# A change to a kernel

A Trainium2 kernel in raw Bass. Each change is traced through the code before it is run; then its result is given, and at the end why.

## The inputs

From the reference program:

~~~python
D_MODEL = 1024
BATCH = 1
SEQ = 256
DEPTH = 2
CHUNK = 64
PLE_DIM = 256
EPS = 1e-6
N_EVEN = (DEPTH + 1) // 2
N_ODD = DEPTH // 2
MIX_WIDTH = D_MODEL
A_HEADS = 8
A_HEAD_DIM = MIX_WIDTH // 2 // A_HEADS
A_WIDTH = A_HEADS * A_HEAD_DIM
GMLP_BLOCK = 128
B_WIDTH = MIX_WIDTH - A_WIDTH
CONV_W = 3
AB_IN = 2 * A_WIDTH + 3 * B_WIDTH
C_HEAD_DIM = 128
C_HEADS = D_MODEL // C_HEAD_DIM
C_WIDTH = C_HEADS * C_HEAD_DIM
D_FF = ((8 * D_MODEL // 3 + 127) // 128) * 128
N_EXPERTS = 8
TOP_K = 2
E_FF = 7 * D_MODEL // 2
kernel_name = "hybrid_gmlp_shortconv_hgrn2_moe_trunk"
_drawn_inputs = setup_inputs
def setup_inputs(seed: int = 0) -> dict:
    key = jax.random.key(seed)
    ks = iter(jax.random.split(key, 32))
    f32 = jnp.float32
    def nrm(shape, scale):
        return jax.random.normal(next(ks), shape, f32) * scale
    return {
        "x": nrm((BATCH, SEQ, D_MODEL), 1.0),
        "p": nrm((DEPTH, BATCH, SEQ, PLE_DIM), 1.0),
        "norm_g": 1.0 + nrm((DEPTH, 4, D_MODEL), 0.1),
        "w_in_ab": nrm((N_EVEN, D_MODEL, AB_IN), D_MODEL ** -0.5),
        "a_ln_g": 1.0 + nrm((N_EVEN, A_WIDTH), 0.1),
        "a_ln_b": nrm((N_EVEN, A_WIDTH), 0.1),
        "a_ws": nrm((N_EVEN, A_HEADS, GMLP_BLOCK, GMLP_BLOCK), GMLP_BLOCK ** -0.5),
        "a_bs": 1.0 + nrm((N_EVEN, A_HEADS, GMLP_BLOCK), 0.1),
        "b_conv": nrm((N_EVEN, CONV_W, B_WIDTH), CONV_W ** -0.5),
        "w_out_ab": nrm((N_EVEN, MIX_WIDTH, D_MODEL), MIX_WIDTH ** -0.5),
        "ffn_w_gu": nrm((N_EVEN, D_MODEL, 2 * D_FF), D_MODEL ** -0.5),
        "ffn_w_down": nrm((N_EVEN, D_FF, D_MODEL), D_FF ** -0.5),
        "w_in_c": nrm((N_ODD, D_MODEL, 4 * C_WIDTH), D_MODEL ** -0.5),
        "lb_param": nrm((DEPTH, C_WIDTH), 0.5),
        "c_onorm_g": 1.0 + nrm((N_ODD, C_WIDTH), 0.1),
        "w_out_c": nrm((N_ODD, C_WIDTH, D_MODEL), C_WIDTH ** -0.5),
        "w_router": nrm((N_ODD, D_MODEL, N_EXPERTS), D_MODEL ** -0.5),
        "b_router": nrm((N_ODD, N_EXPERTS), 0.01),
        "e_w_gu": nrm((N_ODD, N_EXPERTS, D_MODEL, 2 * E_FF), D_MODEL ** -0.5),
        "e_w_down": nrm((N_ODD, N_EXPERTS, E_FF, D_MODEL), E_FF ** -0.5),
        "ple_w_proj": nrm((DEPTH, PLE_DIM, D_MODEL), PLE_DIM ** -0.5),
        "ple_w_gate": nrm((DEPTH, D_MODEL, D_MODEL), D_MODEL ** -0.5),
    }
def setup_inputs(seed=0):
    import zlib
    import numpy as np
    out = dict(_drawn_inputs(seed))
    spreads = {}
    factors = {}
    for name, (base, spread) in spreads.items():
        noise = np.random.default_rng([zlib.crc32(name.encode()), seed]).standard_normal(out[name].shape)
        drawn = base * np.exp(spread * noise) if base else spread * noise
        out[name] = __import__('jax').numpy.asarray(drawn.astype(out[name].dtype))
    for name, factor in factors.items():
        out[name] = (out[name] * factor).astype(out[name].dtype)
    return out
~~~

## The kernel

This version passes the check below. Parts that the changes do not touch are left out, as marked.

~~~python
from contextlib import ExitStack
import concourse.bass as bass
from concourse import mybir
ALU = mybir.AluOpType
ACT = mybir.ActivationFunctionType
AXX = mybir.AxisListType.X
F32 = mybir.dt.float32
F32R = mybir.dt.float32r
BF16 = mybir.dt.bfloat16
I32 = mybir.dt.int32
U8 = mybir.dt.uint8
P = 128
RING = 6
RAW = 3
GW = 2048
HW = GW // 2
N = 512
EPS = 1e-6
V_N00, V_N02, V_N10, V_N12, V_LB0, V_LB1, V_ABS, V_CONV, V_COLS = 0, 8, 16, 24, 32, 40, 48, 56, 68
def trunk(nc, x_d, pT_d, columns_d, norm_g, w_in_ab, a_ln_g, a_ln_b, wsT_d, w_out_ab, ffn_w_gu,
          ffn_w_down, w_in_c, c_onorm_g, w_out_c, w_router, b_router, e_w_gu, e_w_down,
          ple_w_proj, ple_w_gate, out_d):
    _, SEQ, D = x_d.shape
    T = SEQ // P
    KT = D // P
    HK = KT // 2
    FF = ffn_w_down.shape[1]
    FB = FF // 256
    E = e_w_down.shape[1]
    EF = e_w_down.shape[2]
    EU = EF // N
    ITEM = 6 * EU
    XTRA = T * P * 2 // (P + 1)
    ITEMS = E + XTRA
# ... lines 35 to 40 left out
    G_PLE0 = G_FFN + 3 * FB
    G_INC = G_PLE0 + 5
    G_OUTC = G_INC + 16
    G_MOE = G_OUTC + 4
    assert G_MOE % RING == 0 and ITEM % RING == 0 and G_MOE % RAW == 0
    with ExitStack() as ctx:
# ... lines 47 to 51 left out
        w_hi = sb("w_hi", [P, RING, GW], F32R)
        w_lo = sb("w_lo", [P, RING, GW], F32R)
        x = sb("x", [P, T, D])
        xn = sb("xn", [P, T, D])
        xT_hi = sb("xT_hi", [P, KT, SEQ], F32R)
        xT_lo = sb("xT_lo", [P, KT, SEQ], F32R)
        gain = sb("gain", [P, D])
        hT_hi = sb("hT_hi", [P, N], F32R)
        hT_lo = sb("hT_lo", [P, N], F32R)
# ... lines 61 to 63 left out
        before = sb("before", [P, P])
        iota_c = sb("iota_c", [P, P])
        seg = sb("seg", [P, 7, P], U8)
        zeros = sb("zeros", [P, N], BF16)
        junk = sb("junk", [P, T * D], BF16)
        vcol = sb("vcol", [P, V_COLS])
        wr_split = sb("wr_split", [P, KT, 2 * E], F32R)
# ... lines 71 to 80 left out
        PS = ctx.enter_context(nc.psum_tensor("PS", [P, 8, N], F32))
        def area(k, n=1):
            return SC[:, 1024 * k:1024 * (k + n)]
        wr = SC[:, 1024:1024 + KT * E].rearrange("p (k e) -> p k e", k=KT)
# ... lines 85 to 98 left out
        pT_split = ((xT_hi[:, HK:KT, P:2 * P], xT_lo[:, HK:KT, P:2 * P]),
                    (xT_hi[:, HK:KT, 0:P], xT_lo[:, HK:KT, 0:P]))
        sg = junk[:, :].bitcast(F32)[:, 0:N]
        hh = junk[:, :].bitcast(F32)[:, N:2 * N]
        pT_in = SC[:, 4 * 1024 + 512:5 * 1024]
        embeds = (area(6, 2).rearrange("p (t c n) -> p t c n", t=T, c=2),
# ... lines 105 to 122 left out
        ybuf = nc.dram_tensor("ybuf", [ROWS + P, D], F32).ap()
        xbuf = nc.dram_tensor("xbuf", [SEQ, D], F32).ap()
        spare = seg[:, :, :].rearrange("p k n -> p (k n)").bitcast(F32)
# ... lines 126 to 132 left out
        ye_hi, ye_lo = xT_hi[:, :, P:2 * P], xT_lo[:, :, P:2 * P]
        sel = SC[:, 4 * 1024:4 * 1024 + T * P].rearrange("p (t c) -> p t c", t=T)
        x_full = [sem(f"x_full{t}") for t in range(T)]
        raw_full = [(sem(f"raw_full{i}a"), sem(f"raw_full{i}b")) for i in range(RING)]
        hi_done, lo_done, used = sem("hi_done"), sem("lo_done"), sem("used")
# ... lines 138 to 142 left out
        xT_psum, xT_act, xT_ready = sem("xT_psum"), sem("xT_act"), sem("xT_ready")
# ... lines 144 to 146 left out
        x_ready, y_half = sem("x_ready"), sem("y_half")
# ... lines 148 to 152 left out
        silu_done, h_ready, cur_step = sem("silu_done"), sem("h_ready"), sem("cur_step")
        hT_psum, hT_act, hT_ready = sem("hT_psum"), sem("hT_act"), sem("hT_ready")
        pT_act, pT_ready = sem("pT_act"), sem("pT_ready")
        gate_act = sem("gate_act")
# ... lines 157 to 174 left out
        stored = sem("stored")
        more_raw = [area(k, 2) for k in (2, 5, 7)]
        def raw_slot(g):
            return g % RAW if g < G_MOE else g % RING
        def raw_part(g, s):
            k = raw_slot(g)
            return raw[:, k, s * HW:(s + 1) * HW] if k < RAW else more_raw[k - RAW][:, s * HW:(s + 1) * HW]
        def raw_count(g, turns):
            if g < G_MOE:
                return turns * (16 * RING // RAW) + 16 * (g // RAW + 1)
            return turns * 16 + 16 * ((g - G_MOE) // RING + 1 + (G_MOE // RAW if g % RING < RAW else 0))
        def tile_bank(t, final):
            return 4 - 3 * t if final else 4 + 2 * t
        embed_banks = ((0, 1, 2, 3), (0, 3, 6, 7))
        Y_OUT, Y_FFN, Y_PLE0, Y_OUTC, Y_MOE, Y_PLE1 = 0, 2, 5, 7, 9, 10
        ROOT = D ** -0.5
        assert ROOT == 2.0 ** -5
        def o_bank(t):
            return 4 + 2 * t
        def level_bank(n):
# ... lines 195 to 200 stand in the diff
            return lbc[:, 2, 6 + t:7 + t]
        block = ctx.enter_context(nc.Block())
        @block.sync
        def _(sp):
            def load(g, src, turns=0, first=False):
                back = RAW if g < G_MOE or first else RING
                for s in range(2):
                    part = slice(s * HW, (s + 1) * HW)
                    if g >= RAW:
                        sp.wait_ge(lo_done, turns * 2 * RING + (2 * (g - back) + s + 1))
                    sp.dma_start(raw_part(g, s), src[:, part]).then_inc(raw_full[raw_slot(g)][s], 16)
            sp.dma_start(x[:, 0, :], x_d[0, 0:P, :]).then_inc(x_full[0], 16)
            sp.dma_start(vcol[:, :], columns_d).then_inc(columns_full, 16)
            g = G_AB
            for c in (1, 2, 3, 4, 0):
                for h in range(2):
                    load(g, w_in_ab[2 * c + h])
                    if g == G_AB + 1:
                        sp.dma_start(x[:, 1, :], x_d[0, P:2 * P, :]).then_inc(x_full[1], 16)
# ... lines 220 to 230 left out
            with sp.Fori(0, (FB - 1) // 2) as it:
# ... lines 232 to 234 left out
            load_down(G_PLE0 - 1, FB - 1)
# ... lines 236 to 252 left out
            def unit_gu(g, e, u, turns, first=False):
                for q in range(4):
                    if first and q == RAW:
                        sp.wait_ge(o_ready, T)
                    src = e_w_gu[bass.ds(e, 1), bass.ds(u * 4 + q, 1), :, :]
                    load(g + q, src.rearrange("e g p n -> p (e g n)"), turns, first and q < RAW)
            def unit_down(g, e, u, turns):
                for j in range(2):
                    src = dn[bass.ds(e, 1), bass.ds(u * (N * D) + j * 256 * D, 256 * D)]
                    load(g + j, src.rearrange("e (p m) -> p (e m)", p=P), turns)
            def load_item(i, e, following):
                with sp.Fori(0, EU - 1) as u:
                    unit_gu(G_MOE + 4, e, u + 1, i * EU + u)
                    unit_down(G_MOE + 8, e, u, i * EU + u)
                if following is not None:
                    unit_gu(G_MOE + ITEM - 2, following, 0, i * EU)
                    unit_down(G_MOE + ITEM + 2, e, EU - 1, i * EU)
                else:
                    unit_down(G_MOE + ITEM - 2, e, EU - 1, i * EU)
                    load_proj(1, G_MOE + ITEM, i * EU)
            unit_gu(G_MOE, 0, 0, 0, True)
            sp.wait_ge(x_ready, x_count(3, T - 1, 1))
            with sp.Fori(0, E - 1) as i:
                load_item(i, i, i + 1)
            sp.wait_ge(table_ready, 1)
            last_item = sp.value_load(itab[0:1, 0:1], min_val=E - 1, max_val=ITEMS - 1)
            with sp.If(last_item > E - 1):
                with sp.Fori(E - 1, last_item) as i:
                    e = sp.value_load(itab[0:1, bass.ds(i - (E - 2), 1)], min_val=0, max_val=E - 1)
                    following = sp.value_load(itab[0:1, bass.ds(i - (E - 3), 1)], min_val=0, max_val=E - 1)
                    load_item(i, e, following)
# ... lines 284 to 295 stand in the diff
            def step(ins):
                count[0] += 1
                ins.then_inc(pool_step, 1)
                pool.wait_ge(pool_step, count[0])
            step(pool.memset(ident[:, :], 0.0))
            step(pool.affine_select(out=ident[:, :], in_=ident[:, :], compare_op=ALU.not_equal, fill=1.0, base=0,
                                    pattern=[[-1, P]], channel_multiplier=1))
            step(pool.memset(ones[:, :], 1.0))
            step(pool.affine_select(out=before[:, :], in_=ones[:, :], compare_op=ALU.is_gt, fill=0.0, base=0,
                                    pattern=[[1, P]], channel_multiplier=-1))
            pool.memset(zeros[:, :], 0.0).then_inc(consts, 1)
            pool.iota(iota_c[:, :].bitcast(I32), pattern=[[1, P]], base=0, channel_multiplier=0).then_inc(seg_in, 1)
            pool.iota(rt[:, 0:P].bitcast(I32), pattern=[[0, P]], base=0, channel_multiplier=1).then_inc(seg_in, 1)
            pool.wait_ge(lo_done, 2)
            pool.dma_start(wr[:, :, :], w_router).then_inc(router_full, 16)
            pool.dma_start(br[:, :], b_router[0:1, :].broadcast_to([P, E])).then_inc(router_full, 16)
            pool.dma_start(wsT, wsT_d).then_inc(ws_full, 16)
# ... lines 313 to 315 left out
            for n, v in enumerate(gains):
                if n:
                    pool.wait_ge(gain_free, n)
                pool.dma_start(gain[:, :], v.broadcast_to([P, D])).then_inc(gain_full, 16)
                if n == 2:
                    pool.dma_start(ybuf[0:ROWS, :].rearrange("(p a) (b c) -> p (a b) c", p=P, c=N // 2),
                                   zeros[:, :].bitcast(F32).unsqueeze(1).broadcast_to(
                                       [P, ROWS // P * D // (N // 2), N // 2])).then_inc(rows_zero, 16)
# ... lines 324 to 327 left out
            pool.wait_ge(x_ready, x_count(3, T - 1, 1))
# ... lines 329 to 334 left out
            last_item = pool.value_load(itab[0:1, 0:1], min_val=E - 1, max_val=ITEMS - 1)
# ... lines 336 to 341 left out
            with pool.Fori(0, last_item) as i:
# ... lines 343 to 347 left out
            write_rows(last_item)
            pool.wait_ge(rows_written, last_item * 16 + 16)
            pool.wait_ge(gat_done, last_item * 2 + 2)
# ... lines 351 to 354 left out
        def _(pe):
            def split_matmul(out, a_hi, a_lo, b_hi, b_lo, start, stop):
                pe.matmul(out, a_hi, b_hi, start=start, stop=False, skip_group_check=True)
                pe.matmul(out, a_lo, b_hi, start=False, stop=False, skip_group_check=True)
                return pe.matmul(out, a_hi, b_lo, start=False, stop=stop, skip_group_check=True)
            banks_of = ((0, 1), (2, 3), (4, 5), (6, 7), (4, 6), (5, 7), (4, 1), (5, 2))
            OUT, OUT_FINAL = 4, 6
            def part(g, s, t, pair, h, first, last):
                for j in (2 * s, 2 * s + 1):
                    r = slice(j * N, (j + 1) * N)
                    tok = slice(t * P, (t + 1) * P)
                    m = split_matmul(PS[:, banks_of[pair][t], :], xT_hi[:, HK * h + j, tok], xT_lo[:, HK * h + j, tok],
                                     w_hi[:, g % RING, r], w_lo[:, g % RING, r],
                                     first and j == 0, last and j == HK - 1)
                return m
            def half_granule(g, pair, h, first, last, turns=0):
                for s in range(2):
                    pe.wait_ge(lo_done, turns * 2 * RING + (2 * g + s + 1))
                    for t in range(T):
                        m = part(g, s, t, pair, h, first, last)
                    m.then_inc(used, 1)
            def seg(g, pair, h, t, first, last, ready=None, closing=False, turns=0):
                if ready is not None:
                    pe.wait_ge(xT_ready, 2 * (ready + t) + h + 1)
                for s in range(2):
                    if t == 0:
                        pe.wait_ge(lo_done, turns * 2 * RING + (2 * g + s + 1))
                    m = part(g, s, t, pair, h, first, last)
                    if t == T - 1:
                        m.then_inc(used, 1)
                if closing and t == 0:
                    m.then_inc(y_half, 1)
                return m
            def tile_by_tile(granules, ready, turn=(), closing=False, turns=0):
                for t in range(T):
                    for g, pair, h, first, last in granules:
                        if g == granules[-1][0] and t < len(turn):
                            turn[t]()
                        seg(g, pair, h, t, first, last, ready, closing and last, turns)
            def turn_half(src, t, b, final=False):
                for j in range(HK):
                    kt = HK * b + j
                    m = pe.transpose(PS[:, tile_bank(t, final) + b, j * P:(j + 1) * P], src[:, t, kt * P:(kt + 1) * P],
                                     ident[:, :])
                m.then_inc(xT_psum, 1)
            def turn_x(stage, t, final=False):
                for b in range(2):
                    pe.wait_ge(x_ready, x_count(stage, t, b))
# ... lines 403 to 414 left out
            for t in range(T):
                for k in range(4):
                    if t == 0 and k == 2:
                        load_turn(1)
                    seg(G_AB + k, k // 2, k % 2, t, k % 2 == 0, k % 2 == 1, 0)
# ... lines 420 to 446 left out
            seg(G_OUT, OUT, 1, 0, True, False)
# ... lines 448 to 453 left out
            seg(G_OUT + 1, OUT + 1, 1, 0, True, False)
            seg(G_OUT, OUT, 1, 1, True, False)
            pe.wait_ge(yaT_ready, 1)
            seg(G_OUT + 2, OUT, 0, 0, False, True, closing=True)
            seg(G_OUT + 3, OUT + 1, 0, 0, False, True, closing=True)
            seg(G_OUT + 1, OUT + 1, 1, 1, True, False)
            seg(G_OUT + 2, OUT, 0, 1, False, True)
            turn_x(0, 0)
            seg(G_OUT + 3, OUT + 1, 0, 1, False, True)
# ... lines 463 to 473 left out
            def down_part(g, r, c, t, start, stop):
                a = slice((r * T + t) * P, (r * T + t + 1) * P)
                w = slice(r * D + c * N, r * D + (c + 1) * N)
                return split_matmul(PS[:, 4 + 2 * t + c, :], hT_hi[:, a], hT_lo[:, a],
                                    w_hi[:, g % RING, w], w_lo[:, g % RING, w], start, stop)
            def ffn_down(g, n, turns=0, first=False):
                pe.wait_ge(hT_ready, n)
                for r in range(2):
                    pe.wait_ge(lo_done, turns * 2 * RING + (2 * g + r + 1))
# ... lines 483 to 485 left out
                    m.then_inc(used, 1)
            def ffn_last(g, n):
                pe.wait_ge(hT_ready, n)
                pe.wait_ge(lo_done, 2 * g + 2)
                for t in range(T):
                    for c in range(2):
                        for r in range(2):
                            m = down_part(g, r, c, t, False, r == 1)
                            if t == T - 1 and c == 1:
                                m.then_inc(used, 1)
                        if not (t == T - 1 and c == 1):
                            m.then_inc(y_half, 1)
            def gu_seg(k, t):
                seg(G_FFN + k, k // 2, k % 2, t, k % 2 == 0, k % 2 == 1, T)
# ... lines 500 to 512 left out
            with pe.Fori(0, (FB - 3) // 2) as it:
# ... lines 514 to 517 left out
            ffn_last(G_PLE0 - 1, FB)
            def proj_half(layer, g, kk, turns=0, counts=(1, 1)):
                pe.wait_ge(lo_done, turns * 2 * RING + (2 * g + kk + 1))
                for c in range(2):
                    for t in range(T):
                        a_hi, a_lo = (v[:, kk * T + t, :] for v in pT_split[layer])
                        w = slice(kk * D + c * N, kk * D + (c + 1) * N)
                        m = split_matmul(PS[:, embed_banks[layer][2 * c + t], :], a_hi, a_lo,
                                         w_hi[:, g % RING, w], w_lo[:, g % RING, w], kk == 0, kk == 1)
                if counts[kk]:
                    m.then_inc(used, counts[kk])
            def ple_gate(g, stage, xt, following, final, turns=0):
                pair = OUT_FINAL if final else OUT
# ... lines 531 to 542 left out
            def proj_part(n, s):
                h = n % 2
                pe.wait_ge(lo_done, 2 * (G_INC + n) + s + 1)
                for t in range(T):
                    m = part(G_INC + n, s, t, n // 2 % 2, h, h == 0, h == 1)
                m.then_inc(used, 1)
# ... lines 549 to 555 left out
            def level(n):
                pe.wait_ge(qk_ready, n + 1)
                for hd in range(HEADS):
                    for t in range(T):
                        tok = slice(t * P, (t + 1) * P)
                        if n == 0:
                            c = (hd % 2) * SEQ + t * P
                            m = pe.matmul(PS[:, 4 + hd // 2, c:c + P], kT[:, hd, tok], qT[:, hd, tok],
                                          start=True, stop=True, skip_group_check=True)
                        else:
                            w = 2 ** (n - 1)
                            c = (hd % 4 * T + t) * (P // 2)
                            m = pe.matmul(PS[:, level_bank(n) + hd // 4, c:c + P // 2].rearrange("p (m w) -> p m w", w=w),
                                          kT[:, hd, tok],
                                          qT[:, hd, tok].rearrange("p (m e w) -> p m e w", e=2, w=w)[:, :, 1, :],
# ... lines 571 to 622 left out
            seg(G_INC + 14, 1, 0, 0, True, False)
            weigh_values(1)
            seg(G_INC + 15, 1, 1, 0, False, True).then_inc(gate_half, 1)
            seg(G_INC + 14, 1, 0, 1, True, False)
# ... lines 627 to 631 left out
            seg(G_INC + 15, 1, 1, 1, False, True)
# ... lines 633 to 635 left out
            for t in range(T):
                tok = slice(t * P, (t + 1) * P)
# ... lines 638 to 641 left out
                for k in range(KT):
                    if k % HK == 0:
                        pe.wait_ge(xT_ready, 2 * (5 * T + t) + k // HK + 1)
                    o = 2 * E * t
                    pe.matmul(PS[:, 0, o:o + 2 * E], xT_hi[:, k, tok], wr_split[:, k, :],
                              start=(k == 0), stop=False, skip_group_check=True)
                    m = pe.matmul(PS[:, 0, o:o + E], xT_lo[:, k, tok], wr_hi[:, k, :],
                                  start=False, stop=(k == KT - 1), skip_group_check=True)
# ... lines 650 to 667 left out
                    m = pe.transpose(PS[:, 3, t * P:(t + 1) * P], sel[:, t, :], ident[:, :])
                m.then_inc(tsel_psum, 1)
            def turn_src():
                for t in range(T):
                    m = pe.matmul(PS[:, 3, 1:2], sel[:, t, :], token[:, t:t + 1], start=(t == 0), stop=(t == T - 1),
                                  skip_group_check=True)
                m.then_inc(src_psum, 1)
            def turn_xg(n):
                pe.wait_ge(x_rows, n * 16)
                for k in range(KT):
                    m = pe.transpose(PS[:, 6 + k // HK, (k % HK) * P:(k % HK + 1) * P], xg_rows[:, k * P:(k + 1) * P], ident[:, :])
                    if k % HK == HK - 1:
                        m.then_inc(gat_done, 1)
            def turn_rows():
                pe.matmul(PS[:, 3, 0:1], ident[:, :], marks[:, 3:4], start=True, stop=False, skip_group_check=True)
                for t in range(T):
# ... lines 684 to 691 stand in the diff
                        for j in range(HK):
                            if j % 2 == 0:
                                pe.wait_ge(lo_done, turns * 2 * RING + (2 * (g + 2 * side + h) + j // 2 + 1))
                            r = slice(j * N, (j + 1) * N)
                            s = (g + 2 * side + h) % RING
                            m = split_matmul(PS[:, side, :], xT_hi[:, HK * h + j, 0:P], xT_lo[:, HK * h + j, 0:P],
                                             w_hi[:, s, r], w_lo[:, s, r], h == 0 and j == 0, h == 1 and j == HK - 1)
                            if j % 2:
                                m.then_inc(used, 1)
            def unit_turn(n):
                pe.wait_ge(h_ready, n)
                hv = hh.rearrange("p (j q r) -> p j r q", j=2, r=2)
                for j in range(2):
                    for r in range(2):
                        c = (j * 2 + r) * P
                        m = pe.transpose(PS[:, 2, c:c + P], hv[:, j, r, :], ident[:, :])
                m.then_inc(hT_psum, 1)
            def unit_down(g, n, last, turns, first=False):
                pe.wait_ge(hT_ready, n)
                for j in range(2):
                    for r in range(2):
                        pe.wait_ge(lo_done, turns * 2 * RING + (2 * (g + j) + r + 1))
                        for c in range(2):
                            a = slice((j * 2 + r) * P, (j * 2 + r + 1) * P)
                            w = slice(r * D + c * N, r * D + (c + 1) * N)
                            s = (g + j) % RING
                            m = split_matmul(PS[:, 4 + c, :], hT_hi[:, a], hT_lo[:, a],
                                             w_hi[:, s, w], w_lo[:, s, w], first and j == 0 and r == 0,
                                             last and j == 1 and r == 1)
                        m.then_inc(used, 1)
            def last_down(g, n, turns):
                pe.wait_ge(hT_ready, n)
                for j, r, c in ((0, 0, 0), (0, 0, 1), (0, 1, 0), (0, 1, 1), (1, 0, 0), (1, 1, 0), (1, 0, 1), (1, 1, 1)):
                    if c == 0:
                        pe.wait_ge(lo_done, turns * 2 * RING + (2 * (g + j) + r + 1))
                    a = slice((j * 2 + r) * P, (j * 2 + r + 1) * P)
                    w = slice(r * D + c * N, r * D + (c + 1) * N)
                    s = (g + j) % RING
                    m = split_matmul(PS[:, 4 + c, :], hT_hi[:, a], hT_lo[:, a], w_hi[:, s, w], w_lo[:, s, w],
                                     False, j == 1 and r == 1)
                    if c == 1:
                        m.then_inc(used, 1)
# ... lines 734 to 748 stand in the diff
                def unit(u):
                    unit_gu(G_MOE + 4, i * EU + u)
                    unit_down(G_MOE + 8, i * EU + u + (FB + 1), False, i * EU + u)
                    unit_turn(i * EU + u + (FB + 2))
                with pe.Fori(1, EU - 2) as u:
                    unit(u)
                if not last:
                    turn_xg(i + 1)
                unit(EU - 2)
                if last:
                    pe.wait_ge(pT_ready, 2)
                    proj_half(1, G_MOE, 0, i * EU + EU, (0, 2))
                    pe.wait_ge(selT_ready, 1)
                    last_down(G_MOE + ITEM - 2, i * EU + (FB + EU), i * EU)
                else:
                    pe.wait_ge(dst_ready, i + 2)
                    turn_rows()
                    unit_gu(G_MOE + ITEM - 2, i * EU, i * 2 + 4)
                    unit_down(G_MOE + ITEM + 2, i * EU + (FB + EU), True, i * EU)
# ... lines 768 to 770 left out
            gather(0)
            gather(1)
            pe.wait_ge(cur_step, 1)
            turn_rows()
            warm(5)
            unit_gu(G_MOE, 0, 2)
            pe.wait_ge(table_ready, 1)
            last_item = pe.value_load(itab[0:1, 0:1], min_val=E - 1, max_val=ITEMS - 1)
            with pe.Fori(0, last_item) as i:
                item(i, False)
            item(last_item, True)
            for t, c in ((0, 0), (0, 1), (1, 0), (1, 1)):
                if t == 0:
                    pe.wait_ge(ye_ready, c + 1)
                o, q = PS[:, (4, 1)[t] + c, :], slice(HK * c, HK * (c + 1))
                pe.matmul(o, selT[:, t, :], ye_hi[:, q, :], start=True, stop=False, skip_group_check=True)
                pe.matmul(o, selT[:, t, :], ye_lo[:, q, :], start=False, stop=True,
                          skip_group_check=True).then_inc(sc_done, 1)
            proj_half(1, G_MOE, 1, last_item * EU + EU, (0, 2))
            turn_x(4, 0, True)
            for t in range(T):
# ... lines 792 to 799 stand in the diff
                for s in range(2):
                    part = slice(s * HW, (s + 1) * HW)
                    if g >= RING:
                        act.wait_ge(used, turns * 2 * RING + (2 * (g - RING) + s + 1))
                    act.wait_ge(raw_full[raw_slot(g)][s], raw_count(g, turns))
                    act.activation(w_hi[:, g % RING, part], raw_part(g, s), ACT.Copy).then_inc(hi_done, 1)
            def product(g, turns=0):
                act.wait_ge(used, turns * 2 * RING + 2 * g)
            def his(a, b):
                for g in range(a, b):
                    hi(g)
            def xT_half(t, n, v, b, final=False):
                act.wait_ge(xT_psum, 2 * T * n + 2 * t + b + 1)
                for j in range(HK):
                    kt, src = HK * b + j, PS[:, tile_bank(t, final) + b, j * P:(j + 1) * P]
                    m = act.activation(xT_hi[:, kt, t * P:(t + 1) * P], src, ACT.Copy,
# ... lines 816 to 820 left out
            def square_y(t, c, src):
                act.activation(junk[:, t * D + c * N:t * D + (c + 1) * N], src, ACT.Square, scale=ROOT,
# ... lines 823 to 825 left out
            def square_x(t):
                act.activation(junk[:, t * D:(t + 1) * D], x[:, t, :], ACT.Square, scale=ROOT,
# ... lines 828 to 847 left out
            product(G_AB + 2)
            by_tile(av, PS[:, 0:2, :], ACT.Gelu_apprx_tanh, 0, v_gelu)
            his(7, 9)
            product(G_AB + 4)
            by_tile(xb, PS[:, 2:4, :], ACT.Copy, 0, xb_ready)
            his(9, 12)
            product(G_AB + 8)
# ... lines 855 to 859 left out
            product(G_AB + 10)
            act.wait_ge(ybT_ready, 1)
            act.activation(xT_hi[:, HK:KT, :], ybT, ACT.Copy).then_inc(yb_act, 1)
            by_tile(uu, PS[:, 0:2, :], ACT.Gelu_apprx_tanh, 0, u_ready)
            act.wait_ge(yT_psum, 1)
            act.activation(xT_hi[:, 0:HK, :], PS[:, 0:2, :].rearrange("p b (k s) -> p (b k) s", k=2),
# ... lines 866 to 872 left out
            for c in range(2):
                product(G_OUT + 3 + c)
# ... lines 875 to 879 left out
            def silu(b):
# ... lines 881 to 883 left out
                m.then_inc(silu_done, 1)
# ... lines 885 to 887 left out
            product(G_FFN + 2)
# ... lines 889 to 892 left out
            product(G_FFN + 4)
# ... lines 894 to 898 left out
            product(G_FFN + 7)
# ... lines 900 to 902 left out
            with act.Fori(0, (FB - 3) // 2) as it:
                for j in range(2):
                    hi(27 + 3 * j, it)
                    hi(28 + 3 * j, it)
                    product(G_FFN + 10 + 3 * j, it)
# ... lines 908 to 913 left out
            def gate(t, c, final=False):
                act.activation(embeds[1 if final else 0][:, t, c, :], PS[:, tile_bank(t, final) + c, :], ACT.Sigmoid).then_inc(gate_act, 1)
            product(G_PLE0 - 2)
# ... lines 917 to 922 left out
            product(G_PLE0)
# ... lines 924 to 926 left out
            product(G_PLE0 + 1)
            xT(1, 2, None)
            his(52, 54)
            for t in range(T):
                if t:
                    his(54, 56)
                for c in range(2):
                    if t == 0:
                        act.wait_ge(y_half, Y_PLE0 + c + 1)
                    else:
                        product(G_PLE0 + 3 + 2 * c)
                    gate(t, c)
                xT(t, 3, V_N10)
                act.wait_ge(x_ready, x_count(2, t, 1))
                square_x(t)
            his(56, 59)
            product(G_INC + 2)
            by_tile(f_nat[:, :, 0:N], PS[:, 0:2, :], ACT.Copy, 2, f_evac)
            his(59, 61)
            product(G_INC + 4)
            by_tile(f_nat[:, :, N:D], PS[:, 2:4, :], ACT.Copy, 2, f_evac)
            his(61, 62)
            product(G_INC + 6)
            by_tile(q_nat[:, :, 0:N], PS[:, 0:2, :], ACT.Copy, 2, q_evac)
            for b in range(4):
                act.wait_ge(fT_psum, b + 1)
                act.activation(fT[:, 2 * b:2 * b + 2, :], PS[:, 4 + b, :].rearrange("p (h s) -> p h s", h=2),
                               ACT.Sigmoid).then_inc(fT_act, 1)
            his(62, 64)
            product(G_INC + 8)
            by_tile(q_nat[:, :, N:D], PS[:, 2:4, :], ACT.Copy, 2, q_evac)
# ... lines 958 to 962 left out
            product(G_INC + 10)
            by_tile(iv[:, :, 0:N], PS[:, 0:2, :], ACT.Copy, 2, i_evac)
            his(66, 68)
            product(G_INC + 12)
            by_tile(iv[:, :, N:D], PS[:, 2:4, :], ACT.Copy, 2, i_evac)
            his(68, 70)
            product(G_INC + 14)
            act.wait_ge(qk_ready, 4)
            by_tile(gg[:, :, 0:N], PS[:, 0:2, :], ACT.Silu, 2, g_evac)
# ... lines 972 to 977 left out
            for t in range(T):
                if t == 0:
                    act.wait_ge(gate_half, 1)
                else:
                    product(G_INC + 16)
                act.activation(gg[:, t, N:D], PS[:, 2 + t, :], ACT.Silu, scale=rstd(2, t)).then_inc(g_evac, 1)
# ... lines 984 to 994 left out
            act.wait_ge(x_ready, x_count(3, 0, 1))
# ... lines 996 to 998 left out
            for c in range(2):
                product(G_OUTC + 2 + 2 * c)
# ... lines 1001 to 1010 left out
            def xg(n):
                for b in range(2):
                    act.wait_ge(gat_done, n * 2 + (b - 1))
                    for j in range(HK):
                        k = HK * b + j
                        m = act.activation(xT_hi[:, k, 0:P], PS[:, 6 + b, j * P:(j + 1) * P], ACT.Copy,
                                           scale=vcol[:, V_N12 + k:V_N12 + k + 1])
                    m.then_inc(xg_act, 1)
            def unit_silu():
                act.activation(sg, PS[:, 0, :], ACT.Silu).then_inc(silu_done, 1)
# ... lines 1021 to 1023 left out
            def output(g, turns):
                product(g, turns)
                act.activation(yo, PS[:, 4:6, :].rearrange("p b n -> p (b n)"), ACT.Copy).then_inc(y_evac, 1)
            def item(i, last):
                product(G_MOE + 2, i * EU)
# ... lines 1029 to 1031 left out
                hT(i * EU + (FB + 1), 2)
# ... lines 1033 to 1038 left out
                def unit(u, end):
                    for q in (10, 11, 12):
                        hi(G_MOE + q, i * EU + u)
                    product(G_MOE + 8, i * EU + u)
# ... lines 1043 to 1050 left out
                    hT(i * EU + u + (FB + 2), 2)
# ... lines 1052 to 1065 left out
            last_item = act.value_load(itab[0:1, 0:1], min_val=E - 1, max_val=ITEMS - 1)
            with act.Fori(0, last_item) as i:
                item(i, False)
            item(last_item, True)
            ended = last_item * EU + EU
            for c in range(2):
                if c == 0:
                    act.wait_ge(y_half, Y_MOE + 1)
                else:
                    product(G_MOE, ended)
                act.activation(ye_hi[:, HK * c:HK * (c + 1), :],
                               PS[:, 4 + c, :].rearrange("p (k c) -> p k c", k=HK), ACT.Copy).then_inc(ye_act, 1)
            def square_acc(t):
                for c in range(2):
                    act.wait_ge(acc_done, T + 2 * t + c + 1)
                    square_y(t, c, acc[:, t, c * N:(c + 1) * N])
            square_acc(0)
            hi(G_MOE + 4, ended)
            xT_half(0, 6, None, 0, True)
            product(G_MOE + 1, ended)
            xT_half(0, 6, None, 1, True)
            square_acc(1)
            for c in range(2):
                act.wait_ge(y_half, Y_PLE1 + c + 1)
# ... lines 1090 to 1098 stand in the diff
            def emit(ins):
                count[0] += 1
                ins.then_inc(dve_step, 1)
            def settle():
                dve.wait_ge(dve_step, count[0])
            def step(ins):
                emit(ins)
                settle()
            def lo(g, turns=0):
                for s in range(2):
                    part = slice(s * HW, (s + 1) * HW)
                    dve.wait_ge(hi_done, turns * 2 * RING + (2 * g + s + 1))
                    dve.tensor_tensor(w_lo[:, g % RING, part], raw_part(g, s), w_hi[:, g % RING, part].bitcast(F32),
                                      ALU.subtract).then_inc(lo_done, 1)
            def los(a, b):
                for g in range(a, b):
# ... lines 1115 to 1136 left out
            def weigh_y(t, c, gains, src):
                dve.wait_ge(gain_full, 16 * gains)
                m = dve.tensor_tensor(yx[:, t, c, :] if gains == 5 else yg[t][:, c, :], src, gain[:, c * N:(c + 1) * N], ALU.mult)
# ... lines 1140 to 1150 left out
            def add_y(stage, t):
                for c in range(2):
                    xc = x[:, t, c * N:(c + 1) * N]
                    dve.scalar_tensor_tensor(out=xc, in0=yx[:, t, c, :] if stage == 4 else yg[t][:, c, :], scalar=y_rstd(t), in1=xc,
                                             op0=ALU.mult, op1=ALU.add).then_inc(x_ready, 1)
            def xT_half(t, n, v, b, final=False):
                dve.wait_ge(xT_act, 2 * T * n + 2 * t + b + 1)
                for j in range(HK):
                    kt, src = HK * b + j, PS[:, tile_bank(t, final) + b, j * P:(j + 1) * P]
                    dst, up = xT_lo[:, kt, t * P:(t + 1) * P], xT_hi[:, kt, t * P:(t + 1) * P].bitcast(F32)
# ... lines 1161 to 1165 left out
                m.then_inc(xT_ready, 1)
# ... lines 1167 to 1199 left out
            for lv in range(7):
                dve.tensor_scalar(seg[:, lv, :], cmp, float(2 ** lv), None, ALU.is_ge)
# ... lines 1202 to 1222 left out
            dve.wait_ge(used, 2 * (G_AB + 6))
# ... lines 1224 to 1253 left out
            dve.tensor_tensor(xT_lo[:, HK:KT, :], ybT, xT_hi[:, HK:KT, :].bitcast(F32), ALU.subtract).then_inc(yb_ready, 1)
# ... lines 1255 to 1257 left out
            for h in range(AH):
                src = PS[:, 2 + h // 4, (h % 4) * P:(h % 4 + 1) * P].rearrange("p (t d) -> p t d", t=T)
                cols = slice(h * AD, (h + 1) * AD)
# ... lines 1261 to 1265 left out
            dve.tensor_tensor(xT_lo[:, 0:HK, :], PS[:, 0:2, :].rearrange("p b (k s) -> p (b k) s", k=2),
                              xT_hi[:, 0:HK, :].bitcast(F32), ALU.subtract).then_inc(yaT_ready, 1)
# ... lines 1268 to 1275 left out
            for c in range(2):
                dve.wait_ge(used, 2 * (G_OUT + 3 + c))
# ... lines 1278 to 1284 left out
            def hidden(n, b):
                dve.wait_ge(silu_done, n)
                for t in range(T):
                    cols = slice(t * 256, (t + 1) * 256)
# ... lines 1289 to 1304 left out
            with dve.Fori(0, (FB - 3) // 2) as it:
# ... lines 1306 to 1316 left out
            def embed_half(n, t, c):
                g, xc = embeds[n][:, t, c, :], x[:, t, c * N:(c + 1) * N]
                dve.wait_ge(gate_act, 2 * T * n + 2 * t + c + 1)
                step(dve.tensor_tensor(g, g, PS[:, embed_banks[n][2 * c + t], :], ALU.mult))
                dve.tensor_tensor(xc, xc, g, ALU.add).then_inc(x_ready, 1)
            def embed(n, t):
                for c in range(2):
                    embed_half(n, t, c)
# ... lines 1325 to 1332 left out
            dve.wait_ge(used, 2 * G_PLE0)
# ... lines 1334 to 1340 left out
            for t in range(T):
                if t:
                    los(54, 56)
                embed(0, t)
# ... lines 1345 to 1356 left out
            def meet(lv):
# ... lines 1358 to 1362 left out
                else:
# ... lines 1364 to 1366 left out
                    mask = seg[:, lv - 1, :].unsqueeze(1).rearrange(odd, e=2, w=w)[:, :, :, 1, :]
# ... lines 1368 to 1397 left out
            def gains_of(part, count):
                dve.wait_ge(g_evac, count)
                dve.wait_ge(gain_full, 48)
                return dve.tensor_tensor(part[0], part[0], part[1], ALU.mult)
            def norm_o(t):
                dve.wait_ge(o_sq, t + 1)
                heads = slice(t * HEADS, (t + 1) * HEADS)
# ... lines 1405 to 1411 left out
            def gate_o(t):
                step(gains_of((gg[:, t, N:D], gain[:, N:D]), 2 + t))
                dve.tensor_tensor(oo[:, t, :], oo[:, t, :], gg[:, t, :], ALU.mult).then_inc(o_ready, 1)
                dve.wait_ge(o_ready, t + 1)
            step(gains_of((gg[:, :, 0:N], gain[:, 0:N].unsqueeze(1).broadcast_to([P, T, N])), 1))
# ... lines 1417 to 1437 left out
            for c in range(2):
                dve.wait_ge(used, 2 * (G_OUTC + 2 + 2 * c))
# ... lines 1440 to 1510 left out
            def xg(n):
                for b in range(2):
                    dve.wait_ge(xg_act, n * 2 + (b - 1))
                    for j in range(HK):
                        k = HK * b + j
                        m = dve.scalar_tensor_tensor(out=xT_lo[:, k, 0:P], in0=PS[:, 6 + b, j * P:(j + 1) * P],
                                                     scalar=vcol[:, V_N12 + k:V_N12 + k + 1],
                                                     in1=xT_hi[:, k, 0:P].bitcast(F32), op0=ALU.mult, op1=ALU.subtract)
# ... lines 1519 to 1554 left out
            last_item = dve.value_load(itab[0:1, 0:1], min_val=E - 1, max_val=ITEMS - 1)
            lo(77)
            def unit_hidden(n):
                dve.wait_ge(silu_done, n)
                dve.tensor_tensor(hh, sg, PS[:, 1, :], ALU.mult).then_inc(h_ready, 1)
            def rank_gates():
                dve.wait_ge(rows_psum, last_item + 1)
                dve.wait_ge(dst_ready, last_item + 1)
                emit(dve.tensor_copy(cur[:, 0, :].unsqueeze(2), tab[:, 1, :, bass.ds(last_item + 1, 1)]))
# ... lines 1564 to 1574 left out
            def item(i, last):
                unit_hidden(i * EU + (FB + 1))
                lo(G_MOE + 7, i * EU)
                hT(i * EU + (FB + 1), 2)
# ... lines 1579 to 1583 left out
                def unit(u, end):
                    for q in (10, 11, 12):
                        lo(G_MOE + q, i * EU + u)
                    unit_hidden(i * EU + u + (FB + 2))
# ... lines 1588 to 1596 left out
                    hT(i * EU + u + (FB + 2), 2)
# ... lines 1598 to 1609 left out
            dve.wait_ge(used, 2 * (G_MOE + 4))
            with dve.Fori(0, last_item) as i:
# ... lines 1612 to 1616 left out
            item(last_item, True)
# ... lines 1618 to 1621 left out
            def add_acc(t):
                for c in range(2):
                    dve.wait_ge(sc_done, 2 * t + c + 1)
                    part = acc[:, t, c * N:(c + 1) * N]
                    dve.scalar_tensor_tensor(out=part, in0=PS[:, (4, 1)[t] + c, :], scalar=cur[:, 0, t:t + 1], in1=part,
                                             op0=ALU.mult, op1=ALU.add).then_inc(acc_done, 1)
            def weigh_acc(t):
                for c in range(2):
                    dve.wait_ge(acc_done, T + 2 * t + c + 1)
                    weigh_y(t, c, 5, acc[:, t, c * N:(c + 1) * N])
            add_acc(0)
            weigh_acc(0)
            stats_y(3, 0)
            add_y(4, 0)
            add_acc(1)
            xT(0, 6, None, True)
            weigh_acc(1)
            stats_y(3, 1)
            add_y(4, 1)
            lo(G_MOE + 4, last_item * EU + EU)
# ... lines 1642 to 1648 stand in the diff
_LAID_OUT = ["x", "pT", "columns", "norm_g", "w_in_ab", "a_ln_g", "a_ln_b", "a_wsT", "w_out_ab", "ffn_w_gu",
             "ffn_w_down", "w_in_c", "c_onorm_g", "w_out_c", "w_router", "b_router", "e_w_gu", "e_w_down",
             "ple_w_proj", "ple_w_gate"]
def granules(w, sides=1, columns=512):
    n, rows, m = w.shape
    w = w.reshape(n, 2, 4, P, sides, m // sides // columns, columns)
    w = w.transpose(0, 5, 1, 3, 2, 4, 6)
    return w.reshape(n, 2 * m // sides // columns, P, 4 * sides * columns)
def expert_granules(w):
    n, rows, m = w.shape
    w = w.reshape(n, 2, 4, P, 2, m // 1024, 512)
    w = w.transpose(0, 5, 4, 1, 3, 2, 6)
    return w.reshape(n, 4 * (m // 1024), P, GW)
def kernel(**inputs):
    import numpy as _np
    import concourse.bacc as _bacc
# ... lines 1665 to 1686 left out
~~~

## The check

Each version is built for the chip and then run in the instruction-level simulator with its race detector on. The run must end, and the outputs must be finite and agree with the reference within bounds. A version can fail by a data race, a semaphore race, a deadlock, NaN or inf, wrong values, a read of memory that it has not written, or a refusal by the build. The simulator fills memory that was never written with NaN and refuses most reads of bytes that still belong to an earlier tile. The race detector takes semaphore waits and drains, with what follows from them, as order. Queue order serves between TensorE's matmuls and transposes, except in the row-tile case below; on another engine it does not order a compute instruction's write after an earlier compute instruction's read, whatever the distance. It also counts as data races, when nothing orders them, two engines on one PSUM bank and 32-partition quadrant, reads included; two matmuls from different row tiles of one tiling mode into one bank and quadrant; and two Pool instructions in which different Q7 cores both read or both write the same 16 partitions, the cores being counted from each operand's start partition. A wait on an engine's compute instruction covers its earlier compute instructions. Most reads of SBUF or PSUM bytes last written under another tensor's name are refused, padding included.

## Change 1, to the kernel above

~~~diff
--- before.py
+++ after.py
@@ -195,6 +195,7 @@
             return 4 + 2 * (n % 2)
         def x_count(stage, t, c):
             return 2 * (stage * T + t) + c + 1
+        last_banks = (tile_bank(1, True) + 1, tile_bank(0, True))
         def rstd(n, t):
             return ss[:, 6 + t:7 + t] if n == 0 else lbc[:, 2, 2 * (n - 1) + t:2 * (n - 1) + t + 1]
         def y_rstd(t):
@@ -284,12 +285,11 @@
             e = sp.value_load(itab[0:1, bass.ds(last_item - (E - 2), 1)], min_val=0, max_val=E - 1)
             load_item(last_item, e, None)
             load_gate(1, G_MOE + 1, last_item * EU + EU)
-            for t in range(T):
-                for c in range(2):
-                    sp.wait_ge(x_ready, x_count(5, t, c))
-                    sp.dma_start(out_d[0, t * P:(t + 1) * P, c * N:(c + 1) * N],
-                                 x[:, t, c * N:(c + 1) * N]).then_inc(stored, 16)
-            sp.wait_ge(stored, 32 * T)
+            for t, a, b, count in ((0, 0, N, x_count(5, 0, 0)), (0, N, D, x_count(5, 0, 1)), (1, 0, N, x_count(5, 1, 0)),
+                                   (1, N, N + N // 2, x_count(5, 1, 1)), (1, N + N // 2, D, x_count(5, 1, 1) + 1)):
+                sp.wait_ge(x_ready, count)
+                sp.dma_start(out_d[0, t * P:(t + 1) * P, a:b], x[:, t, a:b]).then_inc(stored, 16)
+            sp.wait_ge(stored, 16 * 5)
         @block.gpsimd
         def _(pool):
             count = [0]
@@ -684,8 +684,8 @@
                     m = pe.matmul(PS[:, 3, 0:1], sel[:, t, :], cur[:, 1, t:t + 1], start=False, stop=(t == T - 1),
                                   skip_group_check=True)
                 m.then_inc(rows_psum, 1)
-            def unit_gu(g, turns, tokens=None, sides=(0, 1)):
-                for side in sides:
+            def unit_gu(g, turns, tokens=None):
+                for side in range(2):
                     for h in range(2):
                         if tokens is not None and side == 0:
                             pe.wait_ge(xg_ready, tokens + (h - 1))
@@ -734,15 +734,13 @@
                     elif j == 1 and r == 1:
                         m.then_inc(y_half, 1)
             def item(i, last):
-                pe.wait_ge(silu_done, i * EU + (FB + 1))
-                unit_gu(G_MOE + 4, i * EU, None, (0,))
                 unit_turn(i * EU + (FB + 1))
                 if last:
                     turn_sel()
                 else:
                     pe.wait_ge(sel_ready, i + 2)
                     turn_src()
-                unit_gu(G_MOE + 4, i * EU, None, (1,))
+                unit_gu(G_MOE + 4, i * EU)
                 pe.wait_ge(y_evac, i + 1)
                 unit_down(G_MOE + 8, i * EU + (FB + 1), False, i * EU, True)
                 unit_turn(i * EU + (FB + 2))
@@ -792,8 +790,17 @@
                 for j in range(4):
                     if t == 0 and j == 2:
                         turn_x(4, 1, True)
-                    seg(G_MOE + 1 + j, OUT_FINAL + j // 2, j % 2, t, j % 2 == 0, j % 2 == 1, 6 * T, j % 2 == 1,
-                        last_item * EU + EU)
+                    if t == 0 or j < 2:
+                        seg(G_MOE + 1 + j, OUT_FINAL + j // 2, j % 2, t, j % 2 == 0, j % 2 == 1, 6 * T, j % 2 == 1,
+                            last_item * EU + EU)
+            pe.wait_ge(gate_act, 2 * T + 1)
+            tok = slice((T - 1) * P, T * P)
+            for u, bank in enumerate(last_banks):
+                for k in range(KT):
+                    s, r = (G_MOE + 3 + k // HK) % RING, slice(k % HK * N + u * (N // 2), k % HK * N + (u + 1) * (N // 2))
+                    m = split_matmul(PS[:, bank, 0:N // 2], xT_hi[:, k, tok], xT_lo[:, k, tok], w_hi[:, s, r],
+                                     w_lo[:, s, r], k == 0, k == KT - 1)
+                m.then_inc(used, 2)
         @block.scalar
         def _(act):
             def hi(g, turns=0):
@@ -1090,9 +1097,12 @@
                 gate(0, c, True)
                 if c == 0:
                     xT(1, 6, None, True)
-            for c in range(2):
-                product(G_MOE + 3 + 2 * c, ended)
-                gate(1, c, True)
+            product(G_MOE + 3, ended)
+            gate(1, 0, True)
+            for u in range(2):
+                part = slice(u * (N // 2), (u + 1) * (N // 2))
+                product(G_MOE + 4 + u, ended)
+                act.activation(embeds[1][:, 1, 1, part], PS[:, last_banks[u], 0:N // 2], ACT.Sigmoid).then_inc(gate_act, 1)
         @block.vector
         def _(dve):
             count = [0]
@@ -1642,7 +1652,13 @@
             embed_half(1, 0, 0)
             xT(1, 6, None, True)
             embed_half(1, 0, 1)
-            embed(1, 1)
+            embed_half(1, 1, 0)
+            for u in range(2):
+                part = slice(u * (N // 2), (u + 1) * (N // 2))
+                g, xc = embeds[1][:, 1, 1, part], x[:, 1, N + u * (N // 2):N + (u + 1) * (N // 2)]
+                dve.wait_ge(gate_act, 4 * T + u)
+                step(dve.tensor_tensor(g, g, PS[:, embed_banks[1][3], part], ALU.mult))
+                dve.tensor_tensor(xc, xc, g, ALU.add).then_inc(x_ready, 1)
 _INS = ["x", "p", "norm_g", "w_in_ab", "a_ln_g", "a_ln_b", "a_ws", "a_bs", "b_conv", "w_out_ab", "ffn_w_gu",
         "ffn_w_down", "w_in_c", "lb_param", "c_onorm_g", "w_out_c", "w_router", "b_router", "e_w_gu", "e_w_down",
         "ple_w_proj", "ple_w_gate"]
~~~

### Trace

1. The hunks in order:
   - `last_banks` names two PSUM banks.
   - The SP stores become five pieces, with x_ready counts and a new `stored` total.
   - `unit_gu` loses its `sides` argument and always runs both sides.
   - `item` on PE loses the `silu_done` wait and the early side 0. The whole gate/up unit now follows `turn_src` or `turn_sel`, touching banks 0 and 1.
   - The final PE gate keeps `seg` for t=0 and for j<2 at t=1. Tile 1's second column half becomes two 256-column groups after a `gate_act` wait, each incrementing `used` by 2.
   - ACT splits its last sigmoid in two, each incrementing `gate_act`.
   - DVE splits its last embed in two, each incrementing `x_ready`.

2. Constants are T=2, KT=8, HK=4, N=512 and RING=6. `tile_bank(1, True)` is 1 and `tile_bank(0, True)` is 4, so `last_banks` is (2, 4). `banks_of[6]` is (4,1) and `banks_of[7]` is (5,2). The old target for tile 1, columns 512..1023, was bank 2. `embed_banks[1]` is (0,3,6,7), disjoint from 1, 2, 4 and 5.

3. Does removing `pe.wait_ge(silu_done, i * EU + (FB + 1))` expose bank 0 to a PE write while ACT reads it? `unit_turn(i * EU + (FB + 1))` waits `h_ready` at that same n. DVE raises it in `unit_hidden(n)`, which first waits `silu_done >= n` and then multiplies `sg` by bank 1. The wait therefore covers the sigmoid-linear read of bank 0 by ACT and the DVE read of bank 1. Both sides of `unit_gu` are now behind it, so the removed wait was implied.

4. Could moving side 0 behind `pe.wait_ge(sel_ready, i + 2)` make a cycle? A cycle needs the `sel_ready` producer to wait on `used` from granules G_MOE+4 or +5. The printed ACT consumers at an item's start are `product(G_MOE + 2, i * EU)` and `hT`. The hT step needs the transposes of `unit_turn`, issued before `turn_src`. `lo(G_MOE + 7)` on DVE needs hi of slot G_MOE+7, whose reuse wait is on G_MOE+1, already consumed. The first printed waits that side 0 meets are `hi(G_MOE + 10)` and `hi(G_MOE + 11)` in `unit`. The next one, `hi(G_MOE + 12)`, needs G_MOE+6, which is side 1 and was already behind `turn_src`. The lines that raise `sel_ready` are left out. The printed lines show no cycle.

5. Call signatures: `unit_gu(G_MOE, 0, 2)` and `unit_gu(G_MOE + ITEM - 2, i * EU, i * 2 + 4)` pass `tokens` third, and no printed call still passes `sides`. The granule order is 4,5 then 6,7 as before, so the `used` count of 8 per unit keeps its sequence. `turn_src` and the printed transpose of `turn_sel` write bank 3, not banks 0 or 1.

6. PE tail at t=0: j=0..3 all run. Their `seg` waits cover `lo_done` for G_MOE+1..4, both halves. `y_half` is raised at j=1 and j=3 as before. At t=1 j=0 and j=1 run and raise `used` to base+2*(G_MOE+3), the projection having brought it to base+2*(G_MOE+1). The j=1 segment waits `xT_ready >= 2*(12+1)+1+1 = 28`, the final half of tile 1.

7. Do the new matmuls read the right operands? For k=0 the slot is (G_MOE+3)%6, columns 0..255 at u=0. For k=3 the columns start at 1536. For k=4 the slot is (G_MOE+4)%6, columns 0 again. For k=7 at u=1 they are 1792..2047. In `part`, j picks block j*N and x tile HK*h+j, the same pairing. `tok` is 128..255. Start is set at k=0 and stop at k=7. The slots have no later load, so no overwrite follows. The weights' `lo_done` wait happened earlier on this queue.

8. Bank 2 before u=0 held tile 1's transposes. ACT read them in `xT_half`, then DVE, whose last read raised `xT_ready` to 28. The j=1 wait closes that. The earlier accumulator reads of bank 2 by DVE precede the x update that fed those transposes.

9. Bank 4 before u=1 held tile 0's gate for c=0. ACT reads it in `gate(0, 0, True)`. Layer 0 left `gate_act` at 4, so that read raises it to 5. `pe.wait_ge(gate_act, 2 * T + 1)` is exactly 5, so the read has completed. DVE's transpose reads of bank 4 precede tile 0's own `xT_ready`. Bank 5, perhaps still being read by `gate(0, 1, True)`, is not touched. The start flag clears bits only in the bank written, as the Trainium skill's PSUM page describes, so the two new groups and bank 1 do not disturb each other.

10. Could the new `gate_act` wait deadlock? `gate(0, 0, True)` needs `y_half >= Y_PLE1+1`, raised by PE at t=0, j=1. Nothing that ACT needs before it is behind the new PE wait. The following `xT(1, 6, None, True)` needs transposes issued at t=0, j=2.

11. ACT counts: `product(G_MOE + 3, ended)` matches step 6. The new groups raise `used` to G_MOE+4 and G_MOE+5 doubled, exactly `product(G_MOE + 4 + u, ended)`. While ACT reads bank 2, PE writes only bank 4. `gate_act` goes 6 at (0,1), 7 at (1,0), 8 and 9 for the halves.

12. DVE waits 7 in `embed_half(1, 1, 0)`, then `4 * T + u`, which is 8 and 9. Bank 7, slice `part`, holds the projection of tile 1, columns 512+; PE writes banks 2 and 4 meanwhile. Each multiply is inside `step`, so the add reads a finished `g`. Only one input is PSUM. Writing x after the PE transposes read it is ordered through PE, `used`, ACT and `gate_act`. ACT's second write goes to the other 256 columns of the embed row, so it cannot meet the DVE in-place update.

13. `x_ready` runs 21, 22, 23, 24, 25. The stores wait `x_count(5,0,0)=21`, 22, 23, 24 and 25. They cover columns 0..511, 512..1023, then for tile 1 0..511, 512..767, 768..1023. The rows are complete. Five stores give 80, equal to `16 * 5`.

14. Forecast: all counts agree and every reused bank has a closing wait. The riskiest new access is the u=1 write of bank 4, closed by `pe.wait_ge(gate_act, 2 * T + 1)`. The residual doubt is the unseen `sel_ready` producer of step 4. The version is expected to pass.

Verdict before the run: it passes the check (chance of passing: 93 in 100).

### Result

The version passed the check. It also gave the right result on a Trainium2 chip.

## Why change 1 passed

A near version failed with a data race:

~~~text
PsumBankConflict: PSUM bank conflict (core 0): Activation READ(PS) and the earlier PE WRITE(PS) both use PSUM bank 2, partitions 0-31, and nothing orders them: the earlier instruction is PE instruction #6716 and engine Activation is only synchronized with PE instructions through #6704.
Prior Instruction I-4489 :  PE Matmult out=[dt.float32@PS_set+1280:[[4096, 128], [1, 256]]] in=[dt.float32r@w_lo_set+9984:[[12288, 128], [1, 256]], dt.float32r@xT_hi_set+1920:[[2048, 128], [1, 128]]] start_tensor_calc=False stop_tensor_calc=True tile_size=(128, 128) tile_position=(0, 0)  update:S[used]++1
[cut]
~~~

From that version to this one:

~~~diff
--- before.py
+++ after.py
@@ -196,4 +196,5 @@
         def x_count(stage, t, c):
             return 2 * (stage * T + t) + c + 1
+        last_banks = (tile_bank(1, True) + 1, tile_bank(0, True))
         def rstd(n, t):
             return ss[:, 6 + t:7 + t] if n == 0 else lbc[:, 2, 2 * (n - 1) + t:2 * (n - 1) + t + 1]
@@ -786,23 +787,19 @@
             proj_half(1, G_MOE, 1, last_item * EU + EU, (0, 2))
             turn_x(4, 0, True)
-            def last_seg(g):
-                pe.wait_ge(xT_ready, 2 * (6 * T + T - 1) + 2)
-                tok = slice((T - 1) * P, T * P)
-                for u in range(2):
-                    for j in range(HK):
-                        r = slice(j * N + u * (N // 2), j * N + (u + 1) * (N // 2))
-                        m = split_matmul(PS[:, banks_of[OUT_FINAL + 1][T - 1], u * (N // 2):(u + 1) * (N // 2)],
-                                         xT_hi[:, HK + j, tok], xT_lo[:, HK + j, tok], w_hi[:, g % RING, r],
-                                         w_lo[:, g % RING, r], False, j == HK - 1)
-                    m.then_inc(used, 1)
             for t in range(T):
                 for j in range(4):
                     if t == 0 and j == 2:
                         turn_x(4, 1, True)
-                    if (t, j) == (T - 1, 3):
-                        last_seg(G_MOE + 4)
-                    else:
+                    if t == 0 or j < 2:
                         seg(G_MOE + 1 + j, OUT_FINAL + j // 2, j % 2, t, j % 2 == 0, j % 2 == 1, 6 * T, j % 2 == 1,
                             last_item * EU + EU)
+            pe.wait_ge(gate_act, 2 * T + 1)
+            tok = slice((T - 1) * P, T * P)
+            for u, bank in enumerate(last_banks):
+                for k in range(KT):
+                    s, r = (G_MOE + 3 + k // HK) % RING, slice(k % HK * N + u * (N // 2), k % HK * N + (u + 1) * (N // 2))
+                    m = split_matmul(PS[:, bank, 0:N // 2], xT_hi[:, k, tok], xT_lo[:, k, tok], w_hi[:, s, r],
+                                     w_lo[:, s, r], k == 0, k == KT - 1)
+                m.then_inc(used, 2)
         @block.scalar
         def _(act):
@@ -1105,6 +1102,6 @@
             for u in range(2):
                 part = slice(u * (N // 2), (u + 1) * (N // 2))
-                act.wait_ge(used, ended * 2 * RING + 2 * (G_MOE + 4) + u + 1)
-                act.activation(embeds[1][:, 1, 1, part], PS[:, tile_bank(1, True) + 1, part], ACT.Sigmoid).then_inc(gate_act, 1)
+                product(G_MOE + 4 + u, ended)
+                act.activation(embeds[1][:, 1, 1, part], PS[:, last_banks[u], 0:N // 2], ACT.Sigmoid).then_inc(gate_act, 1)
         @block.vector
         def _(dve):
~~~

The riskiest place is tile 1's last 512 gate columns, now cut in two so that ACT can take one half while PE still computes the other.

The near version kept both halves in bank 2. Its ACT waited `... + 2 * (G_MOE + 4) + u + 1`, then read `PS[:, tile_bank(1, True) + 1, part]`. The message's PE write at PS+1280 is bank 2, column 256 (1280 = 2·512 + 256). It ends the second half, 12 matmuls (4 blocks of 3) after #6704, as far as ACT was synchronized. The cut message does not print the ACT operand; it is likely the first half's sigmoid. The columns were disjoint, the bank was not. The message reports two engines on one bank and 32-partition quadrant, and the Trainium skill's PSUM page gives the same rule for the chip.

Here `last_banks` is (2, 4) and both engines index it by `u`. ACT's read of bank 2 waits `product(G_MOE + 4 + u, ended)` at u=0, so PE's writes there are complete, and PE then writes only bank 4. Bank 4 was read by `gate(0, 0, True)`, the fifth `gate_act` increment, and `pe.wait_ge(gate_act, 2 * T + 1)` waits for exactly 5. Bank 2's transposes were released when `xT_ready` reached 28.

The trace in hindsight. The forecast was right. Steps 8, 9 and 11 decided it: bank 2 is released by `xT_ready` at 28, bank 4 by `gate_act` at 5, and ACT reads bank 2 while PE writes only bank 4. The near version's message confirms that separate banks, not separate columns, are what matter. Recounted: `x_ready` waits 21 to 25, `gate_act` 7, 8 and 9, and `stored` 80.

Step 4 rested on left-out lines, those that raise `sel_ready`. The passing run settles that doubt: delaying side 0 of `unit_gu` makes no deadlock.

To carry over. When a PSUM result is split so that one engine drains the first part while TensorE computes the second, check that the parts lie in different banks (or in different 32-partition quadrants), and that the previous reader of the second part's bank is covered by a wait before the new write.
